# Two-layer hybrid block with pooling, gating, Fourier mixing and latent attention

A Trainium2 kernel in Tile, and a series of changes to it. Each change is traced through the code, then its result is given.

The kernel modulates and projects 1280 tokens through a first layer of pooled and spatially gated branches, then through a second layer that joins Fourier mixing with latent attention. Each fp32 operand of the main products is split into a high and a low float32r part, and `mm3` adds three products of these parts in PSUM for each term. TensorE runs the products, while VectorE and ScalarE evacuate them and, with GpSimd, split and normalise, and most weights arrive by DMA in `raw` tiles and are split into the two-slot `wH` and `wL` tags. Side work is put into `queue` with a due time and is emitted by `tick` as the estimated `clock` advances, so due times fix the program order. Tile derives all waits from that order, and the slabs `S567` are reused for inputs, modulation sums, pooling pads, gate rows and branch outputs.

## The inputs

The reference program's inputs, by name, type and shape:

~~~text
x: float32 [1, 1024, 1024]
c: float32 [1, 1024]
ctx: float32 [1, 256, 1024]
c_ctx: float32 [1024]
ab_w_mod: float32 [1, 1024, 3072]
ab_b_mod: float32 [1, 3072]
ab_w_in: float32 [1, 1024, 2560]
ab_pool_w: float32 [1, 4, 128, 128]
ab_pool_scale: float32 [1, 512]
ab_sgu_w: float32 [1, 4, 128, 128]
ab_sgu_b: float32 [1, 4, 128]
ab_w_out: float32 [1, 1024, 1024]
ab_ln_g: float32 [1, 1024]
ab_ln_b: float32 [1, 1024]
cd_w_mod: float32 [1, 1024, 3072]
cd_b_mod: float32 [1, 3072]
cd_w_in: float32 [1, 1024, 1952]
cd_fnet_w: float32 [1, 512, 512]
cd_q_norm: float32 [1, 256]
cd_kv_norm: float32 [1, 128]
cd_w_q_up: float32 [1, 256, 768]
cd_w_kv_up: float32 [1, 128, 1024]
cd_w_out: float32 [1, 1024, 1024]
cd_ln_g: float32 [1, 1024]
cd_ln_b: float32 [1, 1024]
~~~

## The kernel

This version passes the check below. Parts that the changes do not touch are left out, as marked.

~~~python
import math
from contextlib import ExitStack
import numpy as np
import concourse.bass as bass
import concourse.tile as tile
from concourse import mybir
from concourse.masks import make_identity
F32 = mybir.dt.float32
F32R = mybir.dt.float32r
AF = mybir.ActivationFunctionType
ALU = mybir.AluOpType
AX = mybir.AxisListType
PSUM = bass.MemoryType.PSUM
DRAM = bass.MemoryType.DRAM
P = 128
D = 1024
S = 1024
C = 256
T = S + C
NT = T // P
NL = S // P
KT = D // P
EPS = 1e-6
ALPHA = 4 ** 0.25
WINDOWS = (2, 4, 8, 16)
HEADS = 8
ROPE = 32
NOPE = 64
VD = 64
DK = NOPE + ROPE
SCALE = DK ** -0.5
GRID_W = 64
R_C, R_CC, R_PS, R_G0, R_B0, R_BM0, R_BM1, R_QN, R_KN, R_ALL = 0, 8, 16, 20, 28, 36, 60, 84, 86, 87
def _f(ap):
    return ap.bitcast(F32)
def hybrid_block(tc, A):
    nc = tc.nc
    ctx = ExitStack()
    with ctx:
        _body(nc, tc, A, ctx)
def _body(nc, tc, A, ctx):
    def pool(name, bufs=1, side=None, space=None, stack=ctx):
        kw = {}
        if side:
            kw["side"] = side
        if space is not None:
            kw["space"] = space
        return stack.enter_context(tc.tile_pool(name=name, bufs=bufs, **kw))
    psum = pool("psum", space=PSUM)
    con = pool("con")
    def ps_mm(name, shape=(P, 512)):
        return psum.tile(list(shape), F32, tag="mm", name=name, bufs=3)
    def ps_tr(name, shape=(P, 512)):
        return psum.tile(list(shape), F32, tag="tr", name=name, bufs=4)
    wp = pool("wp", bufs=2)
    keep = pool("keep")
    dram = pool("dram", space=DRAM)
    xn_d = dram.tile([S, D], F32, name="xn_d")
    ident = con.tile([P, P], F32, name="ident")
    make_identity(nc, ident)
    cols = con.tile([P, R_ALL], F32, name="cols")
    gate1_d = dram.tile([1, D], F32, name="gate1_d")
    def slot(pl, k, shape, dt, name):
        return pl.tile(shape, dt, tag=f"s{k}", name=name)
    def split(dH, dL, src, h="v", l="p"):
        if h == "v":
            nc.vector.tensor_copy(dH, src)
        else:
            nc.scalar.copy(dH, src)
        if l == "p":
            nc.gpsimd.tensor_sub(dL, src, _f(dH))
        else:
            nc.vector.tensor_sub(dL, src, _f(dH))
    class Weights:
        def __init__(self):
            self.order, self.state = [], {}
        def add(self, name, src, nk, n, dst=None, eng=None):
            self.order.append(name)
            self.state[name] = dict(src=src, nk=nk, n=n, dst=dst, eng=eng, todo=None)
        def fetch(self, name, lag=0.0, step=3.0, dst=None):
            w = self.state[name]
            if w["todo"] is not None:
                return
            nk, n = w["nk"], w["n"]
            if dst is None:
                h = wp.tile([P, 2048], F32R, tag="wH", name="wH_" + name)
                l = wp.tile([P, 2048], F32R, tag="wL", name="wL_" + name)
            else:
                h, l = dst
            h = h[:, :nk * n].rearrange("p (k n) -> p k n", k=nk)
            l = l[:, :nk * n].rearrange("p (k n) -> p k n", k=nk)
            w["hl"], w["todo"] = (h, l), []
            per = max(1, min(nk, 1024 // n))
            eng = w["eng"] or ("v", "p")
            for i, k0 in enumerate(range(0, nk, per)):
                kk = min(per, nk - k0)
                def step_fn(i=i, k0=k0, kk=kk):
                    split(h[:, k0:k0 + kk, :], l[:, k0:k0 + kk, :], w["raw"][i], eng[0], eng[1])
                def dma_fn(i=i, k0=k0, kk=kk):
                    raw = wp.tile([P, 1024], F32, tag="raw", name=f"raw_{name}_{k0}", bufs=3)
                    rv = raw[:, :kk * n].rearrange("p (k n) -> p k n", k=kk)
                    nc.sync.dma_start(out=rv, in_=w["src"][:, k0:k0 + kk, :])
                    w.setdefault("raw", {})[i] = rv
                w["todo"].append([dma_fn, step_fn, 0])
            for i, it in enumerate(w["todo"]):
                if i < 2:
                    self._go(it, 1)
                defer(lag + i * step, lambda it=it, i=i: (self._go(it, 2), i + 2 < len(w["todo"]) and
                                                         self._go(w["todo"][i + 2], 1)))
        @staticmethod
        def _go(it, upto):
            while it[2] < upto:
                it[it[2]]()
                it[2] += 1
        def use(self, name, ahead=True, lag=4.0, step=3.0):
            self.fetch(name)
            for it in self.state[name]["todo"]:
                self._go(it, 2)
            i = self.order.index(name)
            if ahead and i + 1 < len(self.order):
                self.fetch(self.order[i + 1], lag, step)
            return self.state[name]["hl"]
    W = Weights()
    def w_cols(w, c0, n):
        return w[:, c0:c0 + n].rearrange("(k p) n -> p k n", p=P)
    clock = [0.0]
    queue = []
    busy = [False]
    def defer(dt, fn):
        queue.append((clock[0] + dt, fn))
        queue.sort(key=lambda q: q[0])
    def tick(upto=None):
        if busy[0]:
            return
        busy[0] = True
        while queue and queue[0][0] <= (clock[0] if upto is None else upto):
            queue.pop(0)[1]()
        busy[0] = False
    def flush():
        tick(1e18)
    def spread(fns, dt, lag=0.0):
        for i, fn in enumerate(fns):
            defer(lag + i * dt, fn)
    def mm3(out, terms):
        width = 1
        for d_ in out.shape[1:]:
            width *= d_
        n = 3 * len(terms)
        i = 0
        for aH, aL, bH, bL in terms:
            for a, b in ((aH, bH), (aH, bL), (aL, bH)):
                nc.tensor.matmul(out, lhsT=a, rhs=b, start=(i == 0), stop=(i == n - 1))
                i += 1
            clock[0] += 3 * max(0.107, width * 0.000422)
            if i < n:
                tick()
    def rsqrt(sp, v, n, name, bias=EPS):
        s = sp.tile([P, n], F32, tag="rs_s", name="rs_s" + name, bufs=2)
        e = sp.tile([P, n], F32, tag="rs_e", name="rs_e" + name, bufs=2)
        r = sp.tile([P, n], F32, tag="rs_r", name="rs_r" + name, bufs=2)
        t = sp.tile([P, n], F32, tag="rs_t", name="rs_t" + name, bufs=2)
# ... lines 162 to 171 left out
    rows = ld.tile([R_ALL, P], F32, name="rows")
# ... lines 173 to 180 left out
    ones = hp.tile([P, P], F32, name="ones")
    nc.gpsimd.memset(ones, 1.0)
    tb = hp.tile([P, 8], F32, name="tb")
    scv = hp.tile([P, 2, KT], F32, name="scv")
    mod0 = hp.tile([P, 16, 2], F32, name="mod0")
    mod1 = hp.tile([P, 16, 2], F32, name="mod1")
# ... lines 187 to 201 left out
    mrow = ld.tile([2, 2048], F32, name="mrow")
# ... lines 203 to 210 left out
    def build_block(xs, sc_of, sh_of, hl, name):
        def step(kp):
            pt = ps_tr(f"pt{name}_{kp}", (P, 2, 256))
            for kk in range(2):
                for i in range(2):
                    k = 2 * kp + kk
                    nc.tensor.transpose(pt[:, kk, i * P:(i + 1) * P], xs[i][:, k * P:(k + 1) * P], ident)
            clock[0] += 0.44
            h32 = hp.tile([P, 2, 256], F32, tag="h32", name=f"h32{name}_{kp}", bufs=2)
            for kk in range(2):
                k = 2 * kp + kk
                nc.scalar.activation(h32[:, kk, :], pt[:, kk, :], AF.Identity, bias=sh_of(k), scale=sc_of(k))
            split(hl[:, 0, 2 * kp:2 * kp + 2, :], hl[:, 1, 2 * kp:2 * kp + 2, :], h32, "v", "p" if kp % 2 else "v")
        return [lambda kp=kp: step(kp) for kp in range(4)]
    st0.close()
    st1 = ExitStack()
    h0, steps = [], []
    for b in range(5):
        xs = []
        for i in range(2):
            t = 2 * b + i
            xt = S567[t // 4][:, (t % 4) * D:(t % 4 + 1) * D]
            src = A["x"][t * P:(t + 1) * P, :] if t < NL else A["ctx"][(t - NL) * P:(t - NL + 1) * P, :]
            nc.sync.dma_start(out=xt, in_=src)
            xs.append(xt)
        hl = slot(keep if b in (0, 1) else var, b, [P, 2, KT, 256], F32R, f"h0_{b}")
        cnd = 0 if b < 4 else 1
        steps.append(build_block(xs, lambda k, cnd=cnd: mod0[:, 8 + k, cnd:cnd + 1],
                                 lambda k, cnd=cnd: mod0[:, k, cnd:cnd + 1], hl, f"a{b}"))
        h0.append(hl)
        if b == 1:
            W.add("a0", w_cols(A["ab_w_in"], 0, 256), KT, 256)
            W.fetch("a0", 0.0, 0.0)
            for st in steps[0] + steps[1]:
                st()
            tick()
    spread(steps[2] + steps[3] + steps[4], 0.8, 0.8)
    Y = [s_.rearrange("p (t k c) -> p t k c", t=4, k=KT) for s_ in S567]
    spare = S567[2][:, 2048:4096]
    gate0 = spare.rearrange("p (a d) -> p a d", a=2)
    def y_of(seg, k):
        return Y[seg][:, 0:(4 if seg < 2 else 2), k, :]
    SEG = ((0, 512), (512, 512), (1024, 256))
    def t_group(wh, wl, hs, evac, segs=(0, 1, 2)):
        for sg in segs:
            n = SEG[sg][1]
            for j in range(2):
                ps = ps_mm("ps_mm")
                for bb in range(n // 256):
                    h = hs[2 * sg + bb]
                    mm3(ps[:, bb * 256:(bb + 1) * 256],
                        [(wh[:, k, j * P:(j + 1) * P], wl[:, k, j * P:(j + 1) * P], h[:, 0, k, :], h[:, 1, k, :])
                         for k in range(KT)])
                evac(sg, j, ps[:, :n])
                tick()
    w0, w1 = A["ab_w_in"], A["cd_w_in"]
    for nm, c0 in (("ga0", 512), ("a1", 256), ("ga1", 768), ("v0", 1536), ("v1", 1792), ("u0", 1024), ("u1", 1280),
                   ("gb0", 2048), ("gb1", 2304)):
        W.add(nm, w_cols(w0, c0, 256), KT, 256)
    W.add("o0", w_cols(A["ab_w_out"], 0, 256), KT, 256)
    def aux(src, nk, n, h, l, name):
        raw = wp.tile([P, 1024], F32, tag="raw", name="raw_" + name, bufs=3)
        rv = raw[:, :nk * n].rearrange("p (k n) -> p k n", k=nk)
        nc.sync.dma_start(out=rv, in_=src)
        split(h, l, raw[:, :nk * n], "v", "p")
    def weighted(w, c0, cnds, acc, name, done):
        def step(k):
            raw = wp.tile([P, 1024], F32, tag="raw", name=f"rawm{name}{k}", bufs=3)
            nc.sync.dma_start(out=raw, in_=w[k * P:(k + 1) * P, c0:c0 + 1024])
            def add():
                for i, cn in enumerate(cnds):
                    s = scv[:, cn, k:k + 1]
                    for q in range(2):
                        c = slice(q * 512, (q + 1) * 512)
                        o = acc(i, c)
                        if k == 0:
                            nc.vector.tensor_scalar(o, raw[:, c], s, None, op0=ALU.mult)
                        elif i == 0 or k % 2 == 0:
                            nc.vector.scalar_tensor_tensor(o, raw[:, c], s, o, op0=ALU.mult, op1=ALU.add)
                        else:
                            tmp = hp.tile([P, 512], F32, tag="h32", name="tmp", bufs=2)
                            nc.scalar.activation(tmp, raw[:, c], AF.Copy, scale=s)
                            nc.gpsimd.tensor_add(o, o, tmp)
                if k == KT - 1:
                    defer(5.0, lambda: done(acc))
            defer(3.0, add)
        return [lambda k=k: step(k) for k in range(KT)]
    def gate_rows(b, cnds, dst, name):
        def done(acc):
            out = dst
            if out is None:
                out = wp.tile([P, 1024], F32, tag="raw", name="gate1", bufs=3).rearrange("p (a d) -> p a d", a=1)
            br = wp.tile([P, D], F32, tag="raw", name="br" + name, bufs=3)
            nc.gpsimd.dma_start(out=br, in_=b[0:1, 2048:3072].partition_broadcast(P))
            for i in range(len(cnds)):
                for q in range(2):
                    c = slice(q * 512, (q + 1) * 512)
                    ps = ps_tr("ps_g")
                    nc.tensor.matmul(ps, lhsT=ones, rhs=acc(i, c), start=True, stop=True)
                    clock[0] += 0.86
                    nc.vector.tensor_add(out[:, i, c], ps, br[:, c])
            if dst is None:
                nc.gpsimd.dma_start(out=gate1_d, in_=out[0:1, 0, :])
        return done
    def mod_cols(q):
        def done(acc):
            ps = ps_tr("ps_t1", (P, 8, 2))
            def one(i, j):
                nc.tensor.matmul(ps[:, j, i:i + 1], lhsT=acc(i, slice(j * P, (j + 1) * P)), rhs=ones[:, 0:1],
                                 start=True, stop=True)
                clock[0] += 0.21
            spread([lambda i=i, j=j: one(i, j) for i in range(2) for j in range(8)] + [lambda: mod_add(q, ps)], 0.6)
        return done
    def mod_add(q, ps):
        m = mod1[:, q * 8:(q + 1) * 8, :]
        for c2 in range(2):
            nc.vector.tensor_add(m[:, :, c2], ps[:, :, c2], cols[:, R_BM1 + 8 * q:R_BM1 + 8 * q + 8])
        if q == 1:
            fold()
    def fold():
        nc.vector.tensor_scalar(mod1[:, 8:16, :], mod1[:, 8:16, :], 1.0, 1.0, op0=ALU.mult, op1=ALU.add)
        for c2 in range(2):
            nc.vector.tensor_mul(tb, mod1[:, 8:16, c2], cols[:, R_B0:R_B0 + 8])
            nc.vector.tensor_add(mod1[:, 0:8, c2], mod1[:, 0:8, c2], tb)
            nc.vector.tensor_mul(mod1[:, 8:16, c2], mod1[:, 8:16, c2], cols[:, R_G0:R_G0 + 8])
    def acc_in(slab):
        def acc(i, c):
            h, o = c.start // 512, c.start % 512
            a0 = (2 * i + h) * D + 512 + o
            return slab[:, a0:a0 + c.stop - c.start]
        return acc
    wm0, wm1 = A["ab_w_mod"], A["cd_w_mod"]
    spread(weighted(wm1, 0, (0, 1), acc_in(S567[0]), "m0", mod_cols(0))
           + weighted(wm1, 1024, (0, 1), acc_in(S567[1]), "m1", mod_cols(1))
           + weighted(wm0, 2048, (0, 1), acc_in(S567[0]), "g0", lambda acc: None), 3.6, 16.0)
    sp_ = ExitStack()
    pp = pool("pp", stack=sp_)
    pwH = pp.tile([P, 4 * P], F32R, name="pwH")
    pwL = pp.tile([P, 4 * P], F32R, name="pwL")
    ec = pp.tile([P, 4, 32], F32, name="ec")
    nc.gpsimd.dma_start(out=ec, in_=A["edge"].partition_broadcast(P))
    PADW = 8 + S + 8 + C + 8
    OFF = (8, 8 + 512, 8 + S + 8)
    half_done = set()
    def pool_sums(g, a):
        cur, m = a, 0
        for lv in range(g + 1):
            nx = pp.tile([P, PADW], F32, tag="S", name=f"S{g}{lv}", bufs=2)
            d0, d1 = (-1, 0) if lv == 0 else (-(1 << (lv - 1)), 1 << (lv - 1))
            lo = m - d0
            hi = PADW - m - d1
            eng = nc.gpsimd if lv % 2 else nc.vector
            eng.tensor_add(nx[:, lo:hi], cur[:, lo + d0:hi + d0], cur[:, lo + d1:hi + d1])
            cur, m = nx, max(lo, PADW - hi)
        for q, e0 in enumerate((8, S, 8 + S + 8, 8 + S + C)):
            nc.gpsimd.tensor_mul(cur[:, e0:e0 + 8], cur[:, e0:e0 + 8], ec[:, g, q * 8:(q + 1) * 8])
        return cur
    def pool_diff(g, a, cur, sg):
        n, o = SEG[sg][1], OFF[sg]
        d32 = spare[:, PADW:PADW + 512]
        dH = pp.tile([P, 512], F32R, tag="dH", name="dH")
        dL = pp.tile([P, 512], F32R, tag="dL", name="dL")
        nc.vector.scalar_tensor_tensor(d32[:, :n], cur[:, o:o + n], 1.0 / WINDOWS[g], a[:, o:o + n],
                                       op0=ALU.mult, op1=ALU.subtract)
        split(dH[:, :n], dL[:, :n], d32[:, :n], "s", "v")
        defer(2.5, lambda: pool_mix(g, sg, dH, dL))
    def pool_mix(g, sg, dH, dL):
        n = SEG[sg][1]
        ps = ps_tr("ps_p")
        mm3(ps[:, :n], [(pwH[:, g * P:(g + 1) * P], pwL[:, g * P:(g + 1) * P], dH[:, :n], dL[:, :n])])
        y, pv, sc = y_of(sg, g), ps[:, :n].rearrange("p (t c) -> p t c", c=P), cols[:, R_PS + g:R_PS + g + 1]
        if (sg, g) in half_done:
            nc.vector.scalar_tensor_tensor(y, pv, sc, y, op0=ALU.mult, op1=ALU.mult)
        else:
            nc.scalar.activation(y, pv, AF.Copy, scale=sc)
        half_done.add((sg, g))
    def pool_group(g, a, lag):
        cur = pool_sums(g, a)
        spread([lambda sg=sg: pool_diff(g, a, cur, sg) for sg in range(3)], 2.0, lag)
    for ch in range(2):
        wh, wl = W.use(f"a{ch}")
        if ch == 0:
            aux(A["ab_pool_w"].rearrange("(g c) d -> c g d", c=P), 4, P, pwH, pwL, "pw")
        pads = [pp.tile([P, PADW], F32, tag="pad", name=f"pad{ch}"), spare[:, 0:PADW]]
        for pd in pads:
            for a0 in (0, 8 + S, PADW - 8):
                nc.gpsimd.memset(pd[:, a0:a0 + 8], 0.0)
        def ev_a(sg, j, ps, pads=pads):
            nc.scalar.copy(pads[j][:, OFF[sg]:OFF[sg] + SEG[sg][1]], ps)
        t_group(wh, wl, h0, ev_a)
        pool_group(2 * ch, pads[0], (2.0, 7.0)[ch])
        defer((7.0, 12.0)[ch], lambda ch=ch, pads=pads: pool_group(2 * ch + 1, pads[1], (5.5, 10.5)[ch]))
        wh, wl = W.use(f"ga{ch}")
        def ev_ga(sg, j, ps, ch=ch):
            g = 2 * ch + j
            y, pv, n = y_of(sg, g), ps.rearrange("p (t c) -> p t c", c=P), SEG[sg][1]
            if (sg, g) in half_done:
                sl = hp.tile([P, 512], F32, tag="h32", name="slg", bufs=2)[:, :n]
                nc.scalar.activation(sl, ps, AF.Silu)
                nc.vector.tensor_mul(y, sl.rearrange("p (t c) -> p t c", c=P), y)
            else:
                nc.scalar.activation(y, pv, AF.Silu)
            half_done.add((sg, g))
        t_group(wh, wl, h0, ev_ga)
    flush()
    sp_.close()
    gate_rows(A["ab_b_mod"], (0, 1), gate0, "g0")(acc_in(S567[0]))
    sv = pool("sv", stack=st1)
    wsH = sv.tile([P, 4 * P], F32R, name="wsH")
    wsL = sv.tile([P, 4 * P], F32R, name="wsL")
    bsb = sv.tile([P, 4, P], F32, name="bsb")
    aux(A["ab_sgu_wT"], 4, P, wsH, wsL, "ws")
    nc.gpsimd.dma_start(out=bsb, in_=A["ab_sgu_b"].partition_broadcast(P))
    def v_norm(ch, t, vr):
        mv = sv.tile([P, 4, 2], F32, tag="mv", name="mv", bufs=2)
        for j in range(4):
            bs = sv.tile([P, 6], F32, tag="bs", name="bs", bufs=4)
# ... lines 428 to 430 left out
        vH = sv.tile([P, 512], F32R, tag="vH", name="vH", bufs=3)
        vL = sv.tile([P, 512], F32R, tag="vL", name="vL", bufs=3)
# ... lines 433 to 438 left out
    def v_gate(ch, t, vH, vL):
        pf = ps_tr("pf", (P, 2, P))
        for j in range(2):
            hd = 2 * ch + j
            mm3(pf[:, j, :], [(vH[:, j * P:(j + 1) * P], vL[:, j * P:(j + 1) * P],
                               wsH[:, hd * P:(hd + 1) * P], wsL[:, hd * P:(hd + 1) * P])])
        nc.vector.tensor_add(Y[t // 4][:, t % 4, 4 + 2 * ch:6 + 2 * ch, :], pf, bsb[:, 2 * ch:2 * ch + 2, :])
    for ch in range(2):
        wh, wl = W.use(f"v{ch}")
        for t in range(NT):
# ... lines 449 to 452 left out
            if t % 2 == 0:
                vr = hp.tile([P, 512], F32, tag="h32", name="vr", bufs=2)
# ... lines 455 to 458 left out
    for ch in range(2):
        wh, wl = W.use(f"u{ch}")
        def ev_u(sg, j, ps, ch=ch):
            y = y_of(sg, 4 + 2 * ch + j)
            nc.vector.tensor_mul(y, ps.rearrange("p (t c) -> p t c", c=P), y)
        t_group(wh, wl, h0, ev_u)
    for ch in range(2):
        wh, wl = W.use(f"gb{ch}")
        def ev_g(sg, j, ps, ch=ch):
            y = y_of(sg, 4 + 2 * ch + j)
            sl = hp.tile([P, 512], F32, tag="h32", name="sl", bufs=2)
            n = SEG[sg][1]
            nc.scalar.activation(sl[:, :n], ps, AF.Silu)
            nc.vector.tensor_mul(y, sl[:, :n].rearrange("p (t c) -> p t c", c=P), y)
# ... lines 473 to 497 left out
    def y_split(t):
        yhl = lp.tile([P, 2, KT, P], F32R, tag="yhl", name=f"yhl{t}", bufs=2)
        split(yhl[:, 0], yhl[:, 1], Y[t // 4][:, t % 4], "v", "p" if t else "v")
        return yhl
    def y_mm(ps, yhl, n):
        wh, wl = wo[n]
        mm3(ps[:, (n % 2) * 256:(n % 2 + 1) * 256],
            [(yhl[:, 0, k, :], yhl[:, 1, k, :], wh[:, k, :], wl[:, k, :]) for k in range(KT)])
    def residual(r, bs, ps, q, gate, res):
        c = slice(q * 512, (q + 1) * 512)
        nc.vector.tensor_mul(r[:, c], ps, gate[:, c])
        nc.vector.scalar_tensor_tensor(r[:, c], res[:, c], ALPHA, r[:, c], op0=ALU.mult, op1=ALU.add)
        nc.vector.bn_stats(bs[:, q, :], r[:, c])
    def row_norm(sp, r, bs, name):
        mv = sp.tile([P, 2], F32, tag="mv", name="mv" + name, bufs=2)
        nc.vector.bn_aggr(mv, bs.rearrange("p a b -> p (a b)"))
        rs = rsqrt(sp, mv[:, 1:2], 1, name)
        nb = sp.tile([P, 1], F32, tag="nb", name="nb" + name, bufs=2)
        nc.vector.tensor_scalar(nb, mv[:, 0:1], rs, -1.0, op0=ALU.mult, op1=ALU.mult)
        return rs, nb
# ... lines 518 to 534 left out
    for t in range(NT):
# ... lines 536 to 550 left out
        xt = wp.tile([P, D], F32, tag="raw", name=f"xr{t}", bufs=3)
        nc.sync.dma_start(out=xt, in_=src)
        r = S567[t // 4][:, (t % 4) * D:(t % 4 + 1) * D]
        bs = lp.tile([P, 2, 6], F32, tag="bs", name=f"bs{t}", bufs=2)
# ... lines 555 to 573 left out
    cL = keep2.tile([P, 2 * S + T], F32R, name="cL")
    krn = keep2.tile([P, NT, ROPE], F32, name="krn")
    st_lq, st4 = ExitStack(), ExitStack()
    lq = pool("lq", stack=st_lq)
    def c_post(t, ps, ss):
        lat = t < NL
        rs = rsqrt(lq, ss, 2, "q")
        z = lq.tile([P, 384], F32, tag="z", name="z", bufs=2)
        if lat:
            nc.vector.tensor_scalar(z[:, 0:256], ps[:, 0:256], rs[:, 0:1], None, op0=ALU.mult)
        nc.vector.tensor_scalar(z[:, 256:384], ps[:, 256:384], rs[:, 1:2], None, op0=ALU.mult)
        nc.vector.tensor_copy(krn[:, t, :], ps[:, 384:416])
        defer(2.0, lambda: c_turn(t, z))
    def c_turn(t, z):
# ... lines 588 to 593 left out
        zt = lq.tile([P, 3, P], F32, tag="zt", name="zt", bufs=2)
# ... lines 595 to 602 left out
    for t in range(NT):
# ... lines 604 to 610 left out
        ss = lq.tile([P, 2], F32, tag="ss", name="ss", bufs=2)
        sq = lq.tile([P, 256], F32, tag="sq", name="sq", bufs=1)
# ... lines 613 to 619 left out
    def rope_k():
        ktab = lq.tile([P, 2, NL, ROPE], F32, name="ktab")
        nc.gpsimd.dma_start(out=ktab, in_=A["ropeN"])
        t1 = lq.tile([P, NL, ROPE], F32, name="t1")
        t2 = lq.tile([P, NL, ROPE], F32, name="t2")
        nc.vector.tensor_mul(t1, krn[:, 0:NL, :], ktab[:, 0])
        for ax in range(2):
            for hf in range(2):
                d0, s0 = ax * 16 + hf * 8, ax * 16 + (1 - hf) * 8
                nc.vector.tensor_mul(t2[:, :, d0:d0 + 8], krn[:, 0:NL, s0:s0 + 8], ktab[:, 1, :, d0:d0 + 8])
        nc.vector.tensor_add(krn[:, 0:NL, :], t1, t2)
    defer(6.0, rope_k)
    acc1 = lq.tile([P, D], F32, name="acc1")
    spread(weighted(wm1, 2048, (0,), lambda i, c: acc1[:, c], "g1", gate_rows(A["cd_b_mod"], (0,), None, "g1")), 3.8, 1.0)
    X = slot(var, 7, [P, NL, 512], F32, "X")
# ... lines 635 to 650 left out
    def fold_x(hd, dst):
        c = slice(hd * P, (hd + 1) * P)
        xm = fp.tile([P, 1024], F32, tag="xm", name="xm")
        xpp = fp.tile([P, 4, P], F32, tag="xpp", name="xpp")
        m3 = xm.rearrange("p (t c) -> p t c", c=P)
        nc.gpsimd.tensor_sub(m3[:, 0:4], X[:, 0:4, c], X[:, 4:8, c])
        nc.gpsimd.tensor_add(xpp, X[:, 0:4, c], X[:, 4:8, c])
        nc.gpsimd.tensor_add(m3[:, 4:6], xpp[:, 0:2], xpp[:, 2:4])
        nc.gpsimd.tensor_sub(m3[:, 6:8], xpp[:, 0:2], xpp[:, 2:4])
        split(dst[:, 0], dst[:, 1], xm, "s", "p")
        xh_of[hd] = dst
    defer(8.0, lambda: fold_x(0, fp.tile([P, 2, 1024], F32R, name="xh0")))
    for dst, nm in ((fg, "fg"), (dg, "dg")):
        for ch in range(2):
            wh, wl = W.use(f"{nm}{ch}")
            def ev_s(sg, j, ps, dst=dst, ch=ch):
                nc.scalar.activation(dst[:, 2 * ch + j, sg * 512:(sg + 1) * 512], ps, AF.Silu)
            t_group(wh, wl, h1, ev_s, (0, 1))
# ... lines 669 to 671 left out
    YT = [slot(var, 2 + pr, [P, 2, 2, S], F32R, f"YT{pr}") for pr in range(2)]
    xs4 = slot(var, 4, [P, 2, 2, 1024], F32R, "xs4")
    uv = slot(var, 5, [P, 2, 2, 1024], F32R, "uv")
    def stage1(hd):
        xh = xh_of[hd]
        def xt_(hl, i):
            return xh[:, hl, i * P:(i + 1) * P]
# ... lines 679 to 689 left out
        u5 = fp.tile([P, 2], F32, tag="u5", name="u5", bufs=2)
# ... lines 691 to 699 left out
        u5r = fp.tile([P, 2, 2], F32R, tag="u5r", name="u5r", bufs=2)
        split(u5r[:, 0, :], u5r[:, 1, :], u5, "v", "v")
        return uvh, u5r
    def stage2(hd, uvh, u5r):
# ... lines 704 to 710 left out
        qs = fp.tile([P, 512], F32, tag="xpp", name="qs")
        nc.scalar.copy(qs, pQ)
        y = fp.tile([P, S], F32, tag="xm", name="y")
# ... lines 714 to 732 left out
    for ot in range(4):
        for q in range(2):
            ps = ps_mm("ps_y")
            s = slice(q * 512, (q + 1) * 512)
            mm3(ps, [(fwH[:, i, ot * P:(ot + 1) * P], fwL[:, i, ot * P:(ot + 1) * P],
                      YT[i // 2][:, i % 2, 0, s], YT[i // 2][:, i % 2, 1, s]) for i in range(4)])
            nc.vector.tensor_mul(fg[:, ot, s], ps, fg[:, ot, s])
    flush()
    st4.close()
    st3.close()
    st_var.close()
    st5 = ExitStack()
    ap_ = pool("ap", side="right", stack=st5)
    wqH, wqL = W.use("wq", lag=0.0, step=0.0)
    wkH, wkL = W.use("wk", ahead=False)
    kT = [ap_.tile([DK, 2, T], F32R, name=f"kT{i}") for i in range(2)]
    tab = ap_.tile([P, S], F32, name="tab")
    nc.gpsimd.dma_start(out=tab[NOPE:DK], in_=A["ropeT"][:, 0, :])
    nc.gpsimd.dma_start(out=tab[DK:P], in_=A["ropeT"][:, 1, :])
    krp = [ap_.tile([P, 256], F32, tag=f"{nm}", name="krp", bufs=1) for nm in ("o", "qsw")]
    ckH = cH[:, 2 * S:2 * S + T]
    ckL = cL[:, 2 * S:2 * S + T]
    for i in range(2):
        nc.vector.memset(krp[i][:, 0:DK], 0.0)
    for t in range(NT):
        nc.vector.tensor_copy(krp[t % 2][:, NOPE:DK], krn[:, t, :])
        pt = ps_tr("pt_k")
        nc.tensor.transpose(pt[:DK, :P], krp[t % 2][:, 0:DK], ident)
        s = slice(t * P, (t + 1) * P)
        for i in range(2):
# ... lines 763 to 765 left out
    qT_of, V_of, P_of, mx_of = {}, {}, {}, {}
    def k_piece(hd, sg):
        a0, n = SEG[sg]
        pk = ps_tr("pk")
        cw = slice(hd * NOPE, (hd + 1) * NOPE)
        mm3(pk[0:NOPE, :n], [(wkH[:, 0, cw], wkL[:, 0, cw], ckH[:, a0:a0 + n], ckL[:, a0:a0 + n])])
        kt = kT[hd % 2]
        nc.scalar.copy(kt[0:NOPE, 0, a0:a0 + n], pk[0:NOPE, :n])
        nc.vector.tensor_sub(kt[0:NOPE, 1, a0:a0 + n], pk[0:NOPE, :n], _f(kt[0:NOPE, 0, a0:a0 + n]))
    def q_piece(hd, qq):
        if hd not in qT_of:
            qT_of[hd] = ap_.tile([DK, 2, S], F32R, tag="qT", name=f"qT{hd}", bufs=2)
        qT = qT_of[hd]
        s = slice(qq * 256, (qq + 1) * 256)
        pq = ps_tr("pq")[:, 0:256]
        cw = slice(hd * P, (hd + 1) * P)
        mm3(pq, [(wqH[:, k, cw], wqL[:, k, cw], cH[:, k * S + qq * 256:k * S + qq * 256 + 256],
                  cL[:, k * S + qq * 256:k * S + qq * 256 + 256]) for k in range(2)])
        q32 = ap_.tile([DK, 256], F32, tag="q32", name="q32", bufs=1)
        qs = ap_.tile([P, 256], F32, tag="qsw", name="qsw", bufs=1)
        nc.scalar.activation(q32[0:NOPE], pq[0:NOPE], AF.Copy, scale=SCALE)
        nc.vector.tensor_mul(qs[NOPE:DK], pq[DK:P], tab[DK:P, s])
        nc.vector.tensor_mul(q32[NOPE:DK], pq[NOPE:DK], tab[NOPE:DK, s])
        nc.gpsimd.tensor_add(q32[NOPE:DK], q32[NOPE:DK], qs[NOPE:DK])
        split(qT[:, 0, s], qT[:, 1, s], q32, "s", "p")
    def v_piece(pr, t):
        if pr not in V_of:
            V_of[pr] = ap_.tile([P, NT, 2, 2, VD], F32R, tag="V", name=f"V{pr}", bufs=2)
        V = V_of[pr]
        pv = ps_tr("pv")[:, 0:P]
        ts_ = slice(t * P, (t + 1) * P)
        cw = slice(512 + pr * P, 512 + (pr + 1) * P)
        mm3(pv, [(ckH[:, ts_], ckL[:, ts_], wkH[:, 0, cw], wkL[:, 0, cw])])
        pv3 = pv.rearrange("p (h d) -> p h d", d=VD)
        nc.scalar.copy(V[:, t, :, 0, :], pv3)
        nc.vector.tensor_sub(V[:, t, :, 1, :], pv3, _f(V[:, t, :, 0, :]))
    def s_piece(i, j):
        hd, qt = i // NL, i % NL
        qT, kt = qT_of[hd], kT[hd % 2]
        k0, n = SEG[j]
        qs_ = slice(qt * P, (qt + 1) * P)
        if j == 0:
            mx_of[i] = ap_.tile([P, 10], F32, tag="mx", name="mx", bufs=4), []
        mx, sc = mx_of[i]
        ps = ps_mm(f"s{j}", (P, n))
        sc.append(ps)
        mm3(ps, [(qT[:, 0, qs_], qT[:, 1, qs_], kt[:, 0, k0:k0 + n], kt[:, 1, k0:k0 + n])])
        nc.vector.tensor_reduce(out=mx[:, j:j + 1], in_=ps, axis=AX.X, op=ALU.max)
        if j < 2:
            return
        nc.vector.tensor_reduce(out=mx[:, 3:4], in_=mx[:, 0:3], axis=AX.X, op=ALU.max, negate=True)
        p32 = ap_.tile([P, T], F32, tag="p32", name=f"p32_{i}", bufs=5)
        for e, (e0, en) in enumerate(SEG):
            nc.scalar.activation(p32[:, e0:e0 + en], sc[e], AF.Exp, bias=mx[:, 3:4], scale=1.0,
                                 accum_out=mx[:, 4 + e:5 + e])
        nc.vector.tensor_reduce(out=mx[:, 7:8], in_=mx[:, 4:7], axis=AX.X, op=ALU.add)
        nc.vector.reciprocal(mx[:, 8:9], mx[:, 7:8])
        nc.gpsimd.tensor_scalar(p32, p32, mx[:, 8:9], 1.0, op0=ALU.mult, op1=ALU.mult)
        P_of[i] = p32
    pT_of, av_of = {}, {}
    def t_piece(B, kp):
        pt = ps_tr("pt_p")
        for kk in range(2):
            for i in range(2):
                k = 2 * kp + kk
                nc.tensor.transpose(pt[:, kk * 256 + i * P:kk * 256 + (i + 1) * P],
                                    P_of[2 * B + i][:, k * P:(k + 1) * P], ident)
        pT = ap_.tile([P, 2, 512], F32R, tag="pT", name="pT", bufs=3)
        nc.scalar.copy(pT[:, 0, :], pt)
        nc.vector.tensor_sub(pT[:, 1, :], pt, _f(pT[:, 0, :]))
        pT_of[B, kp] = pT
    def a_piece(B, kp):
        hd, qb = B // 4, B % 4
        if kp == 0:
            av_of[B] = psum.tile([P, 256], F32, tag="av", name="av")
        av = av_of[B]
        pT = pT_of.pop((B, kp))
        for kk in range(2):
            k = 2 * kp + kk
            vv = V_of[hd // 2][:, k, hd % 2].rearrange("p a d -> p (a d)")
            for hl in (1, 0):
                nc.tensor.matmul(av, lhsT=vv, rhs=pT[:, hl, kk * 256:(kk + 1) * 256],
                                 start=(k == 0 and hl == 1), stop=(k == NT - 1 and hl == 0))
        if kp < NT // 2 - 1:
            return
        o = ap_.tile([P, 256], F32, tag="o", name="o", bufs=1)
        lo, hi = (slice(0, 64), slice(64, 128)) if hd % 2 == 0 else (slice(64, 128), slice(0, 64))
        nc.scalar.copy(o[lo], av[hi])
        nc.vector.tensor_add(o[lo], av[lo], o[lo])
        dv = dg[lo, hd // 2, qb * 256:(qb + 1) * 256]
        nc.gpsimd.tensor_mul(dv, dv, o[lo])
    NB = HEADS * 4
    LEAD = 4
    LAG = 2
    ORDER = "TSXATSXATSSXATSXATSXA"
# ... lines 861 to 870 left out
    for B in range(NB):
# ... lines 872 to 887 left out
        for tok in ORDER:
# ... lines 889 to 894 left out
            elif tok == "X":
                if xp_ in extra:
                    fn, a1, a2 = extra[xp_]
                    fn(a1, a2)
                xp_ += 1
            elif tok == "A" and len(behind) > LAG:
                a_piece(*behind.pop(0))
        if hd == HEADS - 1 and qb == 0:
            W.fetch("z0", 2.0, 0.0)
            W.fetch("z1", 2.0, 0.0)
        clock[0] += 8.0
        tick()
    for bk in behind:
        a_piece(*bk)
    flush()
    st5.close()
    st_k.close()
    st6 = ExitStack()
    fin = pool("fin", stack=st6)
    wo = [W.use("z0", ahead=False), W.use("z1", ahead=False)]
    for n in (2, 3):
        hl = fin.tile([P, 2, 2048], F32R, name=f"wz{n}")
        W.state[f"z{n}"]["eng"] = (("v", "p"), ("s", "v"))[n - 2]
        W.fetch(f"z{n}", 0.0, 0.0, dst=(hl[:, 0, :], hl[:, 1, :]))
        wo.append(W.use(f"z{n}", ahead=False))
    gate1 = fin.tile([P, D], F32, name="gate1")
    nc.gpsimd.dma_start(out=gate1, in_=gate1_d.partition_broadcast(P))
    vec = {}
    for nm in ("ab_ln_g", "ab_ln_b", "cd_ln_g", "cd_ln_b"):
        vec[nm] = fin.tile([P, D], F32, name="v_" + nm)
        nc.gpsimd.dma_start(out=vec[nm], in_=A[nm].partition_broadcast(P))
    def z_ready(t):
        s = slice(t * P, (t + 1) * P)
        yhl = fin.tile([P, 2, KT, P], F32R, tag="yhl", name=f"yz{t}", bufs=2)
        for i, src in enumerate((fg, dg)):
            k = slice(4 * i, 4 * i + 4)
            split(yhl[:, 0, k], yhl[:, 1, k], src[:, :, s], "v", "p" if i else "v")
        xt = fin.tile([P, D], F32, tag="xt", name=f"xf{t}", bufs=2)
        nc.sync.dma_start(out=xt, in_=xn_d[s, :])
        nc.gpsimd.tensor_mul(xt, xt, vec["ab_ln_g"])
        nc.gpsimd.tensor_add(xt, xt, vec["ab_ln_b"])
        return yhl, xt
    ready = [z_ready(0), z_ready(1)]
    for t in range(NL):
        yhl, xt = ready[t]
        r = fin.tile([P, D], F32, tag="r", name=f"rz{t}", bufs=2)
        bs = fin.tile([P, 2, 6], F32, tag="bs", name=f"bz{t}", bufs=2)
        for q in range(2):
            ps = ps_mm("ps_z")
            for n in (2 * q, 2 * q + 1):
                y_mm(ps, yhl, n)
            residual(r, bs, ps, q, gate1, xt)
        if t + 2 < NL:
            ready.append(z_ready(t + 2))
        rs, nb = row_norm(fin, r, bs, f"z{t}")
        for q in range(2):
            c = slice(q * 512, (q + 1) * 512)
            nc.scalar.activation(r[:, c], r[:, c], AF.Identity, bias=nb, scale=rs)
            nc.vector.tensor_mul(r[:, c], r[:, c], vec["cd_ln_g"][:, c])
            nc.vector.tensor_add(r[:, c], r[:, c], vec["cd_ln_b"][:, c])
            nc.scalar.dma_start(out=A["out"][t * P:(t + 1) * P, c], in_=r[:, c])
    st6.close()
def _tables():
    edge = np.ones((4, 32), np.float32)
    for g, w in enumerate(WINDOWS):
        for si, L in enumerate((S, C)):
            t = np.arange(L)
            cnt = np.clip(t + w - w // 2, 0, L) - np.clip(t - w // 2, 0, L)
            f = (w / cnt).astype(np.float32)
            edge[g, si * 16:si * 16 + 8] = f[:8]
            edge[g, si * 16 + 8:si * 16 + 16] = f[-8:]
    n = np.arange(512)[:, None]
    k = 2 * np.arange(256)[None, :] + 1
    a = 2 * np.pi * ((n * k) % 1024) / 1024
    dft1 = np.concatenate([np.cos(a), np.sin(a)], 1)
    n = np.arange(256)[:, None]
    m = np.arange(128)[None, :]
    a0 = 2 * np.pi * ((n * 4 * m) % 1024) / 1024
    s0 = np.sin(a0)
    s0[:, 0] = np.cos(np.pi * np.arange(256))
    a2 = 2 * np.pi * ((n * (4 * m + 2)) % 1024) / 1024
    i = np.arange(128)
    ac = 2 * np.pi * ((i[:, None] * i[None, :]) % 128) / 128
    nrm = 1.0 / math.sqrt(1024 * 128)
    dft2 = np.concatenate([
        np.concatenate([np.cos(a0), s0], 1),
        np.concatenate([np.cos(a2), np.sin(a2)], 1),
        np.concatenate([np.cos(ac) * nrm, np.sin(ac) * nrm], 1)], 0)
    rowp = (np.arange(S) // GRID_W).astype(np.float32)
    colp = (np.arange(S) % GRID_W).astype(np.float32)
    inv = (np.float32(10000.0) ** (-np.arange(0, 16, 2, dtype=np.float32) / np.float32(16))).astype(np.float32)
    cos = np.zeros((S, ROPE), np.float32)
    sin = np.zeros((S, ROPE), np.float32)
    for ax, pos in enumerate((rowp, colp)):
        ang = (pos[:, None] * inv).astype(np.float32)
        for hf in range(2):
            o = ax * 16 + hf * 8
            cos[:, o:o + 8] = np.cos(ang)
            sin[:, o:o + 8] = np.sin(ang) * (-1.0 if hf == 0 else 1.0)
    ropeT = (np.stack([cos.T, sin.T], 1) * SCALE).astype(np.float32)
    ropeN = np.stack([cos.reshape(NL, P, ROPE), sin.reshape(NL, P, ROPE)], 0).transpose(2, 0, 1, 3)
    return {"edge": edge, "dft1": dft1.astype(np.float32), "dft2": dft2.astype(np.float32),
            "ropeT": ropeT, "ropeN": np.ascontiguousarray(ropeN)}
def _layout(inputs):
    g = {k: np.asarray(v) for k, v in inputs.items()}
    a = {}
    a["x"], a["ctx"] = g["x"][0], g["ctx"][0]
    a["c"], a["c_ctx"] = g["c"].reshape(1, D), g["c_ctx"].reshape(1, D)
    for nm in ("ab_w_mod", "ab_w_in", "ab_w_out", "cd_w_mod", "cd_w_in", "cd_fnet_w", "cd_w_out"):
        a[nm] = g[nm][0]
    for nm in ("ab_b_mod", "ab_pool_scale", "ab_ln_g", "ab_ln_b", "cd_b_mod", "cd_q_norm", "cd_kv_norm",
               "cd_ln_g", "cd_ln_b"):
        a[nm] = g[nm].reshape(1, -1)
    a["ab_pool_w"] = g["ab_pool_w"][0].reshape(4 * P, P)
    a["ab_sgu_wT"] = g["ab_sgu_w"][0].transpose(2, 0, 1)
# ... lines 1010 to 1018 left out
def kernel(**inputs):
    import concourse.bacc as bacc
    from concourse.bass_utils import run_bass_kernel_spmd
    arrays = _layout(inputs)
    nc = bacc.Bacc("TRN2", target_bir_lowering=False, num_devices=1)
    A = {k: nc.dram_tensor(f"in_{k}", v.shape, F32, kind="ExternalInput").ap() for k, v in arrays.items()}
    A["out"] = nc.dram_tensor("out_x", (S, D), F32, kind="ExternalOutput").ap()
    with tile.TileContext(nc) as tc:
        hybrid_block(tc, A)
    r = run_bass_kernel_spmd(nc, [{f"in_{k}": v for k, v in arrays.items()}], core_ids=[0])
    return r.results[0]["out_x"].reshape(1, S, D)
~~~

## The check

Each version is built for the chip and then run in the instruction-level simulator with its race detector on. The run must end, and the outputs must be finite and agree with the reference within bounds. A version can fail by a data race (a PSUM bank conflict among them), a semaphore race, a deadlock, NaN or inf, wrong values, a read of memory that it has not written, or a refusal by the build. The simulator fills memory that was never written with NaN and refuses most reads of bytes that still belong to an earlier tile. Tile gives a tile its slot at its first write; tiles of one tag take their slots in the order in which the code first writes them, while other ready work may be reordered; a deadlock over slots is found when the kernel is built.

## Change 1, to the kernel above

~~~diff
--- before.py
+++ after.py
@@ -342,7 +342,7 @@
     wm0, wm1 = A["ab_w_mod"], A["cd_w_mod"]
     spread(weighted(wm1, 0, (0, 1), acc_in(S567[0]), "m0", mod_cols(0))
            + weighted(wm1, 1024, (0, 1), acc_in(S567[1]), "m1", mod_cols(1))
-           + weighted(wm0, 2048, (0, 1), acc_in(S567[0]), "g0", lambda acc: None), 3.6, 16.0)
+           + weighted(wm0, 2048, (0, 1), acc_in(S567[0]), "g0", gate_rows(A["ab_b_mod"], (0, 1), gate0, "g0")), 3.6, 16.0)
     sp_ = ExitStack()
     pp = pool("pp", stack=sp_)
     pwH = pp.tile([P, 4 * P], F32R, name="pwH")
~~~

The change makes the last `weighted` sum for `g0` call `gate_rows` into `gate0` from the deferred queue, and keeps the later direct call. Two things are to be checked: whether the deferred write of `gate0` touches no part of `spare` that `pool_sums` or `pool_diff` still needs, and whether the second `gate_rows` call finds the sums in `S567[0]` intact and leaves `gate0` correct.

`gate0` is a view of all 2048 columns of `spare`, and `gate_rows` writes every one. `pads[1]` is columns 0:1304 of the same memory, which `pool_diff` reads as `a`. Program order follows `clock`, counted here from the `weighted` spread. The last `g0` step is due at 16.0 + 23*3.6 = 98.8, its `add` 3.0 later and `done` 5.0 after that, near 107.

One `t_group` charges 10*8*0.324 = 25.9. Three of these, twelve `build_block` steps, six `pool_mix` calls and 32 `one` calls put the end of `a1` near 93. The deferred `pool_group` for group 3 follows 12.0 later, near 105, and its `pool_diff` calls come 10.5, 12.5 and 14.5 after that. The gate rows land before all three, so each call subtracts gate values instead of group 3 channels.

The sums in `S567[0]` lie in columns 512:1024 of each token block, while `y_of` writes 0:512 in this loop. The second call therefore restores `gate0`, but the wrong `d32` has passed through `pool_mix` into `Y`, and the output is wrong.

Verdict: it gives wrong values.

Result: the version gave wrong values.

~~~text
output 0 (1, 1024, 1024): relative error 8.159e-01 (under 2e-2 is asked for); farthest at (0, 913, 809): 4.851012706756592 for -6.899140357971191
~~~

## Change 2, to the kernel above

~~~diff
--- before.py
+++ after.py
@@ -239,8 +239,8 @@
                                  lambda k, cnd=cnd: mod0[:, k, cnd:cnd + 1], hl, f"a{b}"))
         h0.append(hl)
         if b == 1:
-            W.add("a0", w_cols(A["ab_w_in"], 0, 256), KT, 256)
-            W.fetch("a0", 0.0, 0.0)
+            W.add("a1", w_cols(A["ab_w_in"], 256, 256), KT, 256)
+            W.fetch("a1", 0.0, 0.0)
             for st in steps[0] + steps[1]:
                 st()
             tick()
@@ -264,7 +264,7 @@
                 evac(sg, j, ps[:, :n])
                 tick()
     w0, w1 = A["ab_w_in"], A["cd_w_in"]
-    for nm, c0 in (("ga0", 512), ("a1", 256), ("ga1", 768), ("v0", 1536), ("v1", 1792), ("u0", 1024), ("u1", 1280),
+    for nm, c0 in (("ga1", 768), ("a0", 0), ("ga0", 512), ("v0", 1536), ("v1", 1792), ("u0", 1024), ("u1", 1280),
                    ("gb0", 2048), ("gb1", 2304)):
         W.add(nm, w_cols(w0, c0, 256), KT, 256)
     W.add("o0", w_cols(A["ab_w_out"], 0, 256), KT, 256)
@@ -319,7 +319,7 @@
                 nc.tensor.matmul(ps[:, j, i:i + 1], lhsT=acc(i, slice(j * P, (j + 1) * P)), rhs=ones[:, 0:1],
                                  start=True, stop=True)
                 clock[0] += 0.21
-            spread([lambda i=i, j=j: one(i, j) for i in range(2) for j in range(8)] + [lambda: mod_add(q, ps)], 0.6)
+            spread([lambda i=i, j=j: one(i, j) for i in range(2) for j in range(8)] + [lambda: mod_add(q, ps)], 1.4)
         return done
     def mod_add(q, ps):
         m = mod1[:, q * 8:(q + 1) * 8, :]
@@ -342,7 +342,7 @@
     wm0, wm1 = A["ab_w_mod"], A["cd_w_mod"]
     spread(weighted(wm1, 0, (0, 1), acc_in(S567[0]), "m0", mod_cols(0))
            + weighted(wm1, 1024, (0, 1), acc_in(S567[1]), "m1", mod_cols(1))
-           + weighted(wm0, 2048, (0, 1), acc_in(S567[0]), "g0", lambda acc: None), 3.6, 16.0)
+           + weighted(wm0, 2048, (0, 1), acc_in(S567[0]), "g0", lambda acc: None), 4.2, 8.0)
     sp_ = ExitStack()
     pp = pool("pp", stack=sp_)
     pwH = pp.tile([P, 4 * P], F32R, name="pwH")
@@ -384,12 +384,12 @@
         else:
             nc.scalar.activation(y, pv, AF.Copy, scale=sc)
         half_done.add((sg, g))
-    def pool_group(g, a, lag):
+    def pool_group(g, a, lag, step):
         cur = pool_sums(g, a)
-        spread([lambda sg=sg: pool_diff(g, a, cur, sg) for sg in range(3)], 2.0, lag)
-    for ch in range(2):
+        spread([lambda sg=sg: pool_diff(g, a, cur, sg) for sg in range(3)], step, lag)
+    for ch in (1, 0):
         wh, wl = W.use(f"a{ch}")
-        if ch == 0:
+        if ch == 1:
             aux(A["ab_pool_w"].rearrange("(g c) d -> c g d", c=P), 4, P, pwH, pwL, "pw")
         pads = [pp.tile([P, PADW], F32, tag="pad", name=f"pad{ch}"), spare[:, 0:PADW]]
         for pd in pads:
@@ -398,8 +398,8 @@
         def ev_a(sg, j, ps, pads=pads):
             nc.scalar.copy(pads[j][:, OFF[sg]:OFF[sg] + SEG[sg][1]], ps)
         t_group(wh, wl, h0, ev_a)
-        pool_group(2 * ch, pads[0], (2.0, 7.0)[ch])
-        defer((7.0, 12.0)[ch], lambda ch=ch, pads=pads: pool_group(2 * ch + 1, pads[1], (5.5, 10.5)[ch]))
+        pool_group(2 * ch, pads[0], (3.0, 10.5)[ch], 4.6)
+        defer((8.0, 10.5)[ch], lambda ch=ch, pads=pads: pool_group(2 * ch + 1, pads[1], (8.0, 15.0)[ch], (4.0, 4.6)[ch]))
         wh, wl = W.use(f"ga{ch}")
         def ev_ga(sg, j, ps, ch=ch):
             g = 2 * ch + j
~~~

The change processes channel 1 before channel 0 in the `a`/`ga` loop, reorders the weight list to match, and retimes the deferred pooling and modulation steps. Two things are to be checked: whether `ev_a` overwrites `spare` only after every `pool_diff` of the earlier channel has read it, and whether the two `S` slots can always be freed when interleaved `pool_sums` and `pool_diff` calls need them.

Count `clock` from the `weighted` spread. `a1` ends at 25.9 for its `t_group` plus 12*0.44, near 31.2. Group 2's `pool_diff` calls are due near 41.7, 46.3 and 50.9. Group 3's sums are due near 41.7, and its `pool_diff` calls 15.0, 19.6 and 24.2 later, the last near 66. `ga1` ends near 62, and `ev_a` first writes `spare` after `j` = 0 and `j` = 1 of segment 0, another 10.4 on, past 72. Only the memsets come earlier, on columns 0:8, 1032:1040 and 1296:1304, which `pool_diff` never reads. Every read precedes the overwrite.

Group 2's final sum holds one `S` slot while group 3's first level takes the other, so its second level must wait. The holder's remaining readers need that sum, `pads[0]`, `d32` in columns 1304:1816, and `dH`/`dL`. Those last are freed by `pool_mix`, 2.5 after each call against a step of 4.6. None needs an `S` slot, so Tile can issue them first. For channel 0, group 1's second level waits likewise for group 0's sum, whose readers need no `S` slot either. No circle forms. The `m0` sums are last read near 66.4, before the first `g0` `add` near 78.2.

Verdict: it passes the check.

Result: the version passed the check.

## Change 3, on top of change 2

~~~diff
--- before.py
+++ after.py
@@ -239,8 +239,8 @@
                                  lambda k, cnd=cnd: mod0[:, k, cnd:cnd + 1], hl, f"a{b}"))
         h0.append(hl)
         if b == 1:
-            W.add("a1", w_cols(A["ab_w_in"], 256, 256), KT, 256)
-            W.fetch("a1", 0.0, 0.0)
+            W.add("a0", w_cols(A["ab_w_in"], 0, 256), KT, 256)
+            W.fetch("a0", 0.0, 0.0)
             for st in steps[0] + steps[1]:
                 st()
             tick()
@@ -264,7 +264,7 @@
                 evac(sg, j, ps[:, :n])
                 tick()
     w0, w1 = A["ab_w_in"], A["cd_w_in"]
-    for nm, c0 in (("ga1", 768), ("a0", 0), ("ga0", 512), ("v0", 1536), ("v1", 1792), ("u0", 1024), ("u1", 1280),
+    for nm, c0 in (("ga0", 512), ("a1", 256), ("ga1", 768), ("v0", 1536), ("v1", 1792), ("u0", 1024), ("u1", 1280),
                    ("gb0", 2048), ("gb1", 2304)):
         W.add(nm, w_cols(w0, c0, 256), KT, 256)
     W.add("o0", w_cols(A["ab_w_out"], 0, 256), KT, 256)
@@ -319,7 +319,7 @@
                 nc.tensor.matmul(ps[:, j, i:i + 1], lhsT=acc(i, slice(j * P, (j + 1) * P)), rhs=ones[:, 0:1],
                                  start=True, stop=True)
                 clock[0] += 0.21
-            spread([lambda i=i, j=j: one(i, j) for i in range(2) for j in range(8)] + [lambda: mod_add(q, ps)], 1.4)
+            spread([lambda i=i, j=j: one(i, j) for i in range(2) for j in range(8)] + [lambda: mod_add(q, ps)], 0.6)
         return done
     def mod_add(q, ps):
         m = mod1[:, q * 8:(q + 1) * 8, :]
@@ -342,7 +342,7 @@
     wm0, wm1 = A["ab_w_mod"], A["cd_w_mod"]
     spread(weighted(wm1, 0, (0, 1), acc_in(S567[0]), "m0", mod_cols(0))
            + weighted(wm1, 1024, (0, 1), acc_in(S567[1]), "m1", mod_cols(1))
-           + weighted(wm0, 2048, (0, 1), acc_in(S567[0]), "g0", lambda acc: None), 4.2, 8.0)
+           + weighted(wm0, 2048, (0, 1), acc_in(S567[0]), "g0", lambda acc: None), 3.6, 16.0)
     sp_ = ExitStack()
     pp = pool("pp", stack=sp_)
     pwH = pp.tile([P, 4 * P], F32R, name="pwH")
~~~

The change restores the weight list order `a0`, `ga0`, `a1`, `ga1` and the earlier modulation timings, while the loop still runs over `(1, 0)`. Two things are to be checked: whether the `m0` sums in `S567[0]` are read by `mod_cols` before the `g0` sums replace them, and whether the two `wH` and `wL` slots free in the order in which `W.use` and `fetch` need them.

Counted from the `weighted` spread, the last `m0` step is due at 16.0 + 7*3.6 = 41.2, its `add` near 44.2 and `done` near 49.2. The sixteen `one` reads follow at 0.6 spacing, with `mod_add` near 58.8. The first `g0` step is due at 16.0 + 16*3.6 = 73.6, and its `add` writes `S567[0]` near 76.6. The queue is sorted by due time, so all reads are emitted about 18 earlier, and Tile keeps the write behind them.

`a0` is fetched first and keeps one of the two `wH` slots. `W.use("a1")`, from the loop's first pass, takes the other, and its look-ahead fetches `ga1`, whose first write waits for the `a1` matmuls. The look-ahead of `ga1` is `v0`, which waits for the `ga1` matmuls and takes that slot. `a0` then runs from its own slot, and its look-ahead `ga0` waits for the `a0` matmuls. `ga0` finds `a1` already fetched, and `v1` waits for `ga0`.

Each wait is on matmuls whose weights already have a slot, and `wL` moves identically. `fetch` cuts each of these weights into two pieces, so a waiting one holds two of the three `raw` slots and the third still rotates. The order costs prefetch but closes no circle.

Verdict: it passes the check.

Result: the version passed the check.

## Change 4, to the kernel above

~~~diff
--- before.py
+++ after.py
@@ -342,7 +342,7 @@
     wm0, wm1 = A["ab_w_mod"], A["cd_w_mod"]
     spread(weighted(wm1, 0, (0, 1), acc_in(S567[0]), "m0", mod_cols(0))
            + weighted(wm1, 1024, (0, 1), acc_in(S567[1]), "m1", mod_cols(1))
-           + weighted(wm0, 2048, (0, 1), acc_in(S567[0]), "g0", lambda acc: None), 3.6, 16.0)
+           + weighted(wm0, 2048, (0, 1), acc_in(S567[0]), "g0", gate_rows(A["ab_b_mod"], (0, 1), gate0, "g0")), 3.6, 16.0)
     sp_ = ExitStack()
     pp = pool("pp", stack=sp_)
     pwH = pp.tile([P, 4 * P], F32R, name="pwH")
@@ -414,7 +414,6 @@
         t_group(wh, wl, h0, ev_ga)
     flush()
     sp_.close()
-    gate_rows(A["ab_b_mod"], (0, 1), gate0, "g0")(acc_in(S567[0]))
     sv = pool("sv", stack=st1)
     wsH = sv.tile([P, 4 * P], F32R, name="wsH")
     wsL = sv.tile([P, 4 * P], F32R, name="wsL")
~~~

The change moves the only `gate_rows` call for `gate0` from after `sp_.close()` into the deferred completion of the `g0` sums. Two things are to be checked: whether `gate0`, once written, stays unmodified in `spare` until `residual` has read it, and whether the write of `gate0` falls after the last use of `spare` as `pads[1]` and `d32`.

`gate0` covers columns 0:2048 of `spare`. `d32` is columns 1304:1816, which is `gate0[:, 1, 280:792]`. Counted from the `weighted` spread, the gate write is due at 16.0 + 23*3.6 + 3.0 + 5.0, near 107. `a1` ends near 93: three `t_group` calls at 25.9, plus 5.3 for `build_block`, 3.2 for six `pool_mix` calls and 6.7 for 32 `one` calls. Group 3's `pool_group` comes 12.0 later, near 105, and its `pool_diff` calls near 115.5, 117.5 and 119.5. Each writes `d32` into the finished gate rows, and the direct call that would write them again is deleted. `gate0` does not stay unmodified.

`pads[1]` is columns 0:1304 of the same memory, and those three `pool_diff` calls read it as `a`. By then it holds gate rows, so group 3 subtracts gate values from its window means. This fault is met first: one `scalar_tensor_tensor` reads `a` and then delivers `d32`, and `pool_mix` carries the result into `Y` before `residual` uses the damaged gate.

Pooled group 3 and half of the second gate row are both wrong.

Verdict: it gives wrong values.

Result: the version gave wrong values.

~~~text
output 0 (1, 1024, 1024): relative error 8.505e-01 (under 2e-2 is asked for); farthest at (0, 913, 809): 5.540372848510742 for -6.899140357971191
~~~

## Change 5, on top of change 2

~~~diff
--- before.py
+++ after.py
@@ -46,12 +46,18 @@
         if space is not None:
             kw["space"] = space
         return stack.enter_context(tc.tile_pool(name=name, bufs=bufs, **kw))
-    psum = pool("psum", space=PSUM)
+    psums, st_ps = [], [ExitStack()]
+    psums.append(pool("psum", space=PSUM, stack=st_ps[0]))
+    def next_psum(name):
+        st_ps[0].close()
+        st_ps[0] = ctx.enter_context(ExitStack())
+        psums.append(pool(name, space=PSUM, stack=st_ps[0]))
     con = pool("con")
+    TR = (0, 5, 3, 5)
     def ps_mm(name, shape=(P, 512)):
-        return psum.tile(list(shape), F32, tag="mm", name=name, bufs=3)
+        return psums[-1].tile(list(shape), F32, tag="mm", name=name, bufs=3)
     def ps_tr(name, shape=(P, 512)):
-        return psum.tile(list(shape), F32, tag="tr", name=name, bufs=4)
+        return psums[-1].tile(list(shape), F32, tag="tr", name=name, bufs=TR[len(psums)])
     wp = pool("wp", bufs=2)
     keep = pool("keep")
     dram = pool("dram", space=DRAM)
@@ -373,7 +379,7 @@
         nc.vector.scalar_tensor_tensor(d32[:, :n], cur[:, o:o + n], 1.0 / WINDOWS[g], a[:, o:o + n],
                                        op0=ALU.mult, op1=ALU.subtract)
         split(dH[:, :n], dL[:, :n], d32[:, :n], "s", "v")
-        defer(2.5, lambda: pool_mix(g, sg, dH, dL))
+        defer(4.0, lambda: pool_mix(g, sg, dH, dL))
     def pool_mix(g, sg, dH, dL):
         n = SEG[sg][1]
         ps = ps_tr("ps_p")
@@ -741,6 +747,7 @@
     st4.close()
     st3.close()
     st_var.close()
+    next_psum("psum_a")
     st5 = ExitStack()
     ap_ = pool("ap", side="right", stack=st5)
     wqH, wqL = W.use("wq", lag=0.0, step=0.0)
@@ -781,13 +788,13 @@
         cw = slice(hd * P, (hd + 1) * P)
         mm3(pq, [(wqH[:, k, cw], wqL[:, k, cw], cH[:, k * S + qq * 256:k * S + qq * 256 + 256],
                   cL[:, k * S + qq * 256:k * S + qq * 256 + 256]) for k in range(2)])
-        q32 = ap_.tile([DK, 256], F32, tag="q32", name="q32", bufs=1)
+        q32 = ap_.tile([P, 256], F32, tag="q32", name="q32", bufs=1)
         qs = ap_.tile([P, 256], F32, tag="qsw", name="qsw", bufs=1)
-        nc.scalar.activation(q32[0:NOPE], pq[0:NOPE], AF.Copy, scale=SCALE)
-        nc.vector.tensor_mul(qs[NOPE:DK], pq[DK:P], tab[DK:P, s])
-        nc.vector.tensor_mul(q32[NOPE:DK], pq[NOPE:DK], tab[NOPE:DK, s])
+        nc.scalar.activation(q32, pq, AF.Copy, scale=SCALE)
+        nc.vector.tensor_mul(qs[NOPE:DK], q32[DK:P], tab[DK:P, s])
+        nc.gpsimd.tensor_mul(q32[NOPE:DK], q32[NOPE:DK], tab[NOPE:DK, s])
         nc.gpsimd.tensor_add(q32[NOPE:DK], q32[NOPE:DK], qs[NOPE:DK])
-        split(qT[:, 0, s], qT[:, 1, s], q32, "s", "p")
+        split(qT[:, 0, s], qT[:, 1, s], q32[0:DK], "s", "p")
     def v_piece(pr, t):
         if pr not in V_of:
             V_of[pr] = ap_.tile([P, NT, 2, 2, VD], F32R, tag="V", name=f"V{pr}", bufs=2)
@@ -837,7 +844,7 @@
     def a_piece(B, kp):
         hd, qb = B // 4, B % 4
         if kp == 0:
-            av_of[B] = psum.tile([P, 256], F32, tag="av", name="av")
+            av_of[B] = psums[-1].tile([P, 256], F32, tag="av", name="av", bufs=1)
         av = av_of[B]
         pT = pT_of.pop((B, kp))
         for kk in range(2):
@@ -909,6 +916,7 @@
     flush()
     st5.close()
     st_k.close()
+    next_psum("psum_b")
     st6 = ExitStack()
     fin = pool("fin", stack=st6)
     wo = [W.use("z0", ahead=False), W.use("z1", ahead=False)]
@@ -954,6 +962,7 @@
             nc.vector.tensor_add(r[:, c], r[:, c], vec["cd_ln_b"][:, c])
             nc.scalar.dma_start(out=A["out"][t * P:(t + 1) * P, c], in_=r[:, c])
     st6.close()
+    st_ps[0].close()
 def _tables():
     edge = np.ones((4, 32), np.float32)
     for g, w in enumerate(WINDOWS):
@@ -991,7 +1000,7 @@
             o = ax * 16 + hf * 8
             cos[:, o:o + 8] = np.cos(ang)
             sin[:, o:o + 8] = np.sin(ang) * (-1.0 if hf == 0 else 1.0)
-    ropeT = (np.stack([cos.T, sin.T], 1) * SCALE).astype(np.float32)
+    ropeT = np.stack([cos.T, sin.T], 1)
     ropeN = np.stack([cos.reshape(NL, P, ROPE), sin.reshape(NL, P, ROPE)], 0).transpose(2, 0, 1, 3)
     return {"edge": edge, "dft1": dft1.astype(np.float32), "dft2": dft2.astype(np.float32),
             "ropeT": ropeT, "ropeN": np.ascontiguousarray(ropeN)}
~~~

The change splits PSUM into three successive pools, scales all of `pq` into `q32`, stores `ropeT` unscaled, and delays `pool_mix`. Two things are to be checked: whether each pool fits the eight banks and no tile of an earlier pool is used after `next_psum`, and whether `SCALE` reaches every row of `q32` exactly once with `q32` and `tab` partitions matching.

`TR[len(psums)]` gives 5, 3 and 5 `tr` slots, and each tile fits one 2 KiB bank. The first pool has 3 `mm` and 5 `tr`, eight banks. `psum_a` has 3 `mm`, 3 `tr` and 1 `av`, seven. `psum_b` serves `ps_z` through 3 `mm` slots. Both `next_psum` calls stand after a `flush()`, so deferred holders of a PSUM tile, such as `mod_add` with `ps`, have run. New tiles come from `psums[-1]`, and the tiles in `sc` and `av_of` are consumed before the second switch. Each pool fits and no old tile is used.

`nc.scalar.activation(q32, pq, AF.Copy, scale=SCALE)` scales all 128 rows, and `ropeT` is now plain cosine and sine, so each row gets `SCALE` once. VectorE multiplies `q32[DK:P]` by `tab[DK:P, s]`, both SBUF inputs starting at partition 96. GpSimd multiplies rows 64:96 of both, and that write is disjoint from the VectorE read. The Trainium skill's PSUM page bars GpSimd from PSUM, and here its operands are in SBUF. `split` takes `q32[0:DK]`, the 96 rows of `qT`. With `pool_mix` 4.0 after its `pool_diff`, a later `dH` at most waits for that product, which itself needs no new `dH`.

Verdict: it passes the check.

Result: the version passed the check.

## Change 6, on top of change 5

~~~diff
--- before.py
+++ after.py
@@ -814,18 +814,21 @@
         if j == 0:
             mx_of[i] = ap_.tile([P, 10], F32, tag="mx", name="mx", bufs=4), []
         mx, sc = mx_of[i]
-        ps = ps_mm(f"s{j}", (P, n))
-        sc.append(ps)
+        if j < 2:
+            sc.append(psums[-1].tile([P, 512 + 512 * j], F32, tag=f"s{j}", name=f"s{j}", bufs=2 - j))
+        ps = sc[0][:, :] if j == 0 else sc[1][:, (j - 1) * 512:(j - 1) * 512 + n]
         mm3(ps, [(qT[:, 0, qs_], qT[:, 1, qs_], kt[:, 0, k0:k0 + n], kt[:, 1, k0:k0 + n])])
-        nc.vector.tensor_reduce(out=mx[:, j:j + 1], in_=ps, axis=AX.X, op=ALU.max)
+        if j == 0:
+            nc.vector.tensor_reduce(out=mx[:, 0:1], in_=ps, axis=AX.X, op=ALU.max)
         if j < 2:
             return
-        nc.vector.tensor_reduce(out=mx[:, 3:4], in_=mx[:, 0:3], axis=AX.X, op=ALU.max, negate=True)
+        nc.vector.tensor_reduce(out=mx[:, 1:2], in_=sc[1][:, 0:768], axis=AX.X, op=ALU.max)
+        nc.vector.tensor_reduce(out=mx[:, 3:4], in_=mx[:, 0:2], axis=AX.X, op=ALU.max, negate=True)
         p32 = ap_.tile([P, T], F32, tag="p32", name=f"p32_{i}", bufs=5)
-        for e, (e0, en) in enumerate(SEG):
-            nc.scalar.activation(p32[:, e0:e0 + en], sc[e], AF.Exp, bias=mx[:, 3:4], scale=1.0,
+        for e, (e0, en) in ((1, (512, 768)), (0, (0, 512))):
+            nc.scalar.activation(p32[:, e0:e0 + en], sc[e][:, :en], AF.Exp, bias=mx[:, 3:4], scale=1.0,
                                  accum_out=mx[:, 4 + e:5 + e])
-        nc.vector.tensor_reduce(out=mx[:, 7:8], in_=mx[:, 4:7], axis=AX.X, op=ALU.add)
+        nc.vector.tensor_reduce(out=mx[:, 7:8], in_=mx[:, 4:6], axis=AX.X, op=ALU.add)
         nc.vector.reciprocal(mx[:, 8:9], mx[:, 7:8])
         nc.gpsimd.tensor_scalar(p32, p32, mx[:, 8:9], 1.0, op0=ALU.mult, op1=ALU.mult)
         P_of[i] = p32
@@ -962,7 +965,6 @@
             nc.vector.tensor_add(r[:, c], r[:, c], vec["cd_ln_b"][:, c])
             nc.scalar.dma_start(out=A["out"][t * P:(t + 1) * P, c], in_=r[:, c])
     st6.close()
-    st_ps[0].close()
 def _tables():
     edge = np.ones((4, 32), np.float32)
     for g, w in enumerate(WINDOWS):
@@ -1000,7 +1002,7 @@
             o = ax * 16 + hf * 8
             cos[:, o:o + 8] = np.cos(ang)
             sin[:, o:o + 8] = np.sin(ang) * (-1.0 if hf == 0 else 1.0)
-    ropeT = np.stack([cos.T, sin.T], 1)
+    ropeT = (np.stack([cos.T, sin.T], 1) * SCALE).astype(np.float32)
     ropeN = np.stack([cos.reshape(NL, P, ROPE), sin.reshape(NL, P, ROPE)], 0).transpose(2, 0, 1, 3)
     return {"edge": edge, "dft1": dft1.astype(np.float32), "dft2": dft2.astype(np.float32),
             "ropeT": ropeT, "ropeN": np.ascontiguousarray(ropeN)}
~~~

The change replaces the three score tiles with `s0` and a two-bank `s1`, merges their max and exp passes, drops the final `st_ps[0].close()`, and stores `ropeT` multiplied by `SCALE`. Two things are to be checked: whether the `s0` and `s1` slots fit PSUM and each read covers only written columns, and whether the rope rows of `q32` carry `SCALE` exactly once.

`s0` is [P, 512], one bank, with `bufs` 2. `s1` is [P, 1024], two banks, with `bufs` 1. With 3 `tr` and 1 `av`, `psum_a` holds 2 + 2 + 3 + 1 = 8 banks. The product for `j` = 1 fills columns 0:512 of `s1`, and `j` = 2 fills 512:768, so each stays in one bank. The max and exp passes read 0:768 of `s1` and 0:512 of `s0`, and the sums land in `mx[:, 4:6]`. All of that is written. The dropped close is covered because `next_psum` entered that stack into `ctx`.

In the version it starts from, `nc.scalar.activation(q32, pq, AF.Copy, scale=SCALE)` already scales all 128 rows of `pq`. The products that follow read `q32[DK:P]` and `q32[NOPE:DK]`, both scaled, and multiply them by `tab`, loaded from `ropeT`. The diff multiplies `ropeT` by `SCALE` again.

Rows 64:96 thus carry `SCALE` twice, 1/96 instead of 96 ** -0.5, while rows 0:64 carry it once. The rotary part of every score is 0.102 of its size, so the softmax weights and the attention output are wrong.

Verdict: it gives wrong values.

Result: the version gave wrong values.

~~~text
output 0 (1, 1024, 1024): relative error 2.394e-01 (under 2e-2 is asked for); farthest at (0, 691, 995): -3.6952359676361084 for 3.4109106063842773
~~~
